# PSUM re-partitioning so the expert dot products read the token activations from PSUM, with the pipelined front stages moved onto the remaining banks

A Trainium2 kernel in raw Bass, reviewed for correctness before it was run.

## The reference

~~~python
import jax, jax.numpy as jnp
from jax import lax
import numpy as np
D_MODEL = 1024
BATCH = 1
SEQ = 1024
DEPTH = 1
N_HEADS = 8
QK_NOPE_DIM = 64
QK_ROPE_DIM = 32
QK_DIM = QK_NOPE_DIM + QK_ROPE_DIM
V_DIM = 64
Q_LORA = 256
KV_LORA = 256
ROPE_THETA = 10000.0
Q_BLOCK = 128
F_GROUPS = 4
F_GROUP_DIM = 128
F_DIM = F_GROUPS * F_GROUP_DIM
N_BRANCH = 2
IN_DIM = Q_LORA + KV_LORA + QK_ROPE_DIM + F_DIM + N_BRANCH * D_MODEL
SPLITS = (Q_LORA, Q_LORA + KV_LORA, Q_LORA + KV_LORA + QK_ROPE_DIM, Q_LORA + KV_LORA + QK_ROPE_DIM + F_DIM)
PEER_HEADS = 8
PEER_NKEYS = 128
PEER_EXPERTS = PEER_NKEYS * PEER_NKEYS
PEER_QDIM = 256
PEER_HALF = PEER_QDIM // 2
PEER_TOPK = 16
PEER_CHUNK = 128
DN_ALPHA = (2.0 * DEPTH) ** 0.25
DN_BETA = (8.0 * DEPTH) ** -0.25
LN_EPS = 1e-5
RMS_EPS = 1e-6
kernel_name = "hybrid_mla_fnet_peer_deepnorm_encoder"
def layer_norm(x, g, b):
    xf = x.astype(jnp.float32)
    mu = jnp.mean(xf, axis=-1, keepdims=True)
    var = jnp.mean(jnp.square(xf - mu), axis=-1, keepdims=True)
    y = (xf - mu) * lax.rsqrt(var + LN_EPS) * g.astype(jnp.float32) + b.astype(jnp.float32)
    return y.astype(x.dtype)
def rms_norm(x, g):
    xf = x.astype(jnp.float32)
    y = xf * lax.rsqrt(jnp.mean(jnp.square(xf), axis=-1, keepdims=True) + RMS_EPS) * g.astype(jnp.float32)
    return y.astype(x.dtype)
def rotary_tables(seq_len):
    pos = jnp.arange(seq_len, dtype=jnp.float32)
    inv = 1.0 / (ROPE_THETA ** (jnp.arange(0, QK_ROPE_DIM, 2, dtype=jnp.float32) / QK_ROPE_DIM))
    ang = pos[:, None] * inv[None, :]
    return jnp.cos(ang), jnp.sin(ang)
def apply_rope(x, cos, sin):
    xf = x.astype(jnp.float32)
    half = QK_ROPE_DIM // 2
    x1, x2 = xf[..., :half], xf[..., half:]
    return jnp.concatenate([x1 * cos - x2 * sin, x2 * cos + x1 * sin], axis=-1).astype(x.dtype)
def mla_branch(c_q, c_kv, k_rope_raw, q_norm_g, kv_norm_g, w_uq, w_uk, w_uv, w_o_attn, cos, sin):
    B, S, _ = c_q.shape
    q = (rms_norm(c_q, q_norm_g) @ w_uq).reshape(B, S, N_HEADS, QK_DIM) * (QK_DIM ** -0.5)
    q_nope = q[..., :QK_NOPE_DIM]
    q_rope = apply_rope(q[..., QK_NOPE_DIM:], cos[None, :, None, :], sin[None, :, None, :])
    c = rms_norm(c_kv, kv_norm_g)
    k_nope = (c @ w_uk).reshape(B, S, N_HEADS, QK_NOPE_DIM)
    v = (c @ w_uv).reshape(B, S, N_HEADS, V_DIM)
    k_rope = apply_rope(k_rope_raw, cos[None], sin[None])
    nb = S // Q_BLOCK
    qn_blocks = q_nope.reshape(B, nb, Q_BLOCK, N_HEADS, QK_NOPE_DIM).transpose(1, 0, 2, 3, 4)
    qr_blocks = q_rope.reshape(B, nb, Q_BLOCK, N_HEADS, QK_ROPE_DIM).transpose(1, 0, 2, 3, 4)
    def attend(blk):
        qn, qr = blk
        s = (jnp.einsum('bqhd,bkhd->bhqk', qn, k_nope, preferred_element_type=jnp.float32)
             + jnp.einsum('bqhr,bkr->bhqk', qr, k_rope, preferred_element_type=jnp.float32))
        p = jax.nn.softmax(s, axis=-1).astype(v.dtype)
        return jnp.einsum('bhqk,bkhd->bqhd', p, v)
    o = lax.map(attend, (qn_blocks, qr_blocks))
    o = o.transpose(1, 0, 2, 3, 4).reshape(B, S, N_HEADS * V_DIM)
    return o @ w_o_attn
def fourier_branch(z, w_fourier):
    B, S, _ = z.shape
    zf = z.astype(jnp.float32).reshape(B, S, F_GROUPS, F_GROUP_DIM)
    y = jnp.fft.fft2(zf, axes=(1, 3), norm='ortho').real
    return y.astype(z.dtype).reshape(B, S, F_DIM) @ w_fourier
def peer(x, w_q, keys, w_u, w_v):
    B, S, D = x.shape
    T = B * S
    xt = x.reshape(T, D)
    q = (xt @ w_q).reshape(T, PEER_HEADS, 2, PEER_HALF)
    s_half = jnp.einsum('thcd,hcnd->thcn', q, keys, preferred_element_type=jnp.float32)
    sv, si = lax.top_k(s_half, PEER_TOPK)
    cand = (sv[:, :, 0, :, None] + sv[:, :, 1, None, :]).reshape(T, PEER_HEADS, PEER_TOPK * PEER_TOPK)
    cv, ci = lax.top_k(cand, PEER_TOPK)
    ia = jnp.take_along_axis(si[:, :, 0], ci // PEER_TOPK, axis=-1)
    ib = jnp.take_along_axis(si[:, :, 1], ci % PEER_TOPK, axis=-1)
    expert = (ia * PEER_NKEYS + ib).reshape(T, PEER_HEADS * PEER_TOPK)
    gate = jax.nn.softmax(cv, axis=-1).reshape(T, PEER_HEADS * PEER_TOPK)
    nc = T // PEER_CHUNK
    hk = PEER_HEADS * PEER_TOPK
    def run(blk):
        xc, ec, gc = blk
        u = jnp.take(w_u, ec, axis=0)
        h = jnp.einsum('cd,ced->ce', xc, u, preferred_element_type=jnp.float32)
        a = (jax.nn.gelu(h, approximate=False) * gc).astype(x.dtype)
        return jnp.einsum('ce,ced->cd', a, jnp.take(w_v, ec, axis=0))
    y = lax.map(run, (xt.reshape(nc, PEER_CHUNK, D), expert.reshape(nc, PEER_CHUNK, hk), gate.reshape(nc, PEER_CHUNK, hk)))
    return y.reshape(B, S, D)
def setup_inputs(seed: int = 0) -> dict:
    key = jax.random.key(seed)
    ks = jax.random.split(key, 24)
    f32 = jnp.float32
    def nrm(k, shape, scale):
        return jax.random.normal(k, shape, f32) * scale
    L = DEPTH
    return {
        'x': nrm(ks[0], (BATCH, SEQ, D_MODEL), 1.0),
        'ln0_g': 1.0 + nrm(ks[1], (D_MODEL,), 0.02),
        'ln0_b': nrm(ks[2], (D_MODEL,), 0.02),
        'w_in': nrm(ks[3], (L, D_MODEL, IN_DIM), D_MODEL ** -0.5),
        'b_in': nrm(ks[4], (L, IN_DIM), 0.02),
        'q_norm_g': 1.0 + nrm(ks[5], (L, Q_LORA), 0.02),
        'kv_norm_g': 1.0 + nrm(ks[6], (L, KV_LORA), 0.02),
        'w_uq': nrm(ks[7], (L, Q_LORA, N_HEADS * QK_DIM), Q_LORA ** -0.5),
        'w_uk': nrm(ks[8], (L, KV_LORA, N_HEADS * QK_NOPE_DIM), KV_LORA ** -0.5),
        'w_uv': nrm(ks[9], (L, KV_LORA, N_HEADS * V_DIM), DN_BETA * KV_LORA ** -0.5),
        'w_o_attn': nrm(ks[10], (L, N_HEADS * V_DIM, D_MODEL), (N_HEADS * V_DIM) ** -0.5),
        'w_fourier': nrm(ks[11], (L, F_DIM, D_MODEL), DN_BETA * F_DIM ** -0.5),
        'w_out': nrm(ks[12], (L, D_MODEL, D_MODEL), DN_BETA * D_MODEL ** -0.5),
        'b_out': nrm(ks[13], (L, D_MODEL), 0.02),
        'ln1_g': 1.0 + nrm(ks[14], (L, D_MODEL), 0.02),
        'ln1_b': nrm(ks[15], (L, D_MODEL), 0.02),
        'peer_w_q': nrm(ks[16], (L, D_MODEL, PEER_HEADS * PEER_QDIM), D_MODEL ** -0.5),
        'peer_keys': nrm(ks[17], (L, PEER_HEADS, 2, PEER_NKEYS, PEER_HALF), PEER_HALF ** -0.5),
        'peer_w_u': nrm(ks[18], (L, PEER_EXPERTS, D_MODEL), D_MODEL ** -0.5),
        'peer_w_v': nrm(ks[19], (L, PEER_EXPERTS, D_MODEL), DN_BETA),
        'ln2_g': 1.0 + nrm(ks[20], (L, D_MODEL), 0.02),
        'ln2_b': nrm(ks[21], (L, D_MODEL), 0.02),
    }
def reference(x, ln0_g, ln0_b, w_in, b_in, q_norm_g, kv_norm_g, w_uq, w_uk, w_uv, w_o_attn, w_fourier,
              w_out, b_out, ln1_g, ln1_b, peer_w_q, peer_keys, peer_w_u, peer_w_v, ln2_g, ln2_b):
    B, S, D = x.shape
    cos, sin = rotary_tables(S)
    h = layer_norm(x, ln0_g, ln0_b)
    for l in range(DEPTH):
        p = h @ w_in[l] + b_in[l]
        c_q, c_kv, k_r, z_f, g_logits = jnp.split(p, SPLITS, axis=-1)
        y_a = mla_branch(c_q, c_kv, k_r, q_norm_g[l], kv_norm_g[l], w_uq[l], w_uk[l], w_uv[l], w_o_attn[l], cos, sin)
        y_f = fourier_branch(z_f, w_fourier[l])
        g = jax.nn.sigmoid(g_logits.astype(jnp.float32)).astype(h.dtype).reshape(B, S, N_BRANCH, D)
        m = g[:, :, 0, :] * y_a + g[:, :, 1, :] * y_f
        h = layer_norm(DN_ALPHA * h + (m @ w_out[l] + b_out[l]), ln1_g[l], ln1_b[l])
        h = layer_norm(DN_ALPHA * h + peer(h, peer_w_q[l], peer_keys[l], peer_w_u[l], peer_w_v[l]), ln2_g[l], ln2_b[l])
    return h
_drawn_inputs = setup_inputs
def setup_inputs(seed=0):
    import zlib
    import numpy as np
    out = dict(_drawn_inputs(seed))
    spreads = {}
    factors = {'b_in': 3.416, 'q_norm_g': 8.0, 'kv_norm_g': 8.0, 'ln2_g': 2.958, 'ln2_b': 2.748}
    for name, (base, spread) in spreads.items():
        noise = np.random.default_rng([zlib.crc32(name.encode()), seed]).standard_normal(out[name].shape)
        drawn = base * np.exp(spread * noise) if base else spread * noise
        out[name] = __import__('jax').numpy.asarray(drawn.astype(out[name].dtype))
    for name, factor in factors.items():
        out[name] = (out[name] * factor).astype(out[name].dtype)
    return out
~~~

## The kernel before

This version passed the check below.

Parts that the change does not touch are left out, as marked.

~~~python
import math
from contextlib import ExitStack
import concourse.bass as bass
import numpy as np
from concourse import mybir
D = 1024
S = 1024
H, NOPE, ROPE, VD = 8, 64, 32, 64
QK = NOPE + ROPE
LORA = 256
FG, FD = 4, 128
PH, NK, HALF, TOPK = 8, 128, 128, 16
P = 128
ALPHA = 2.0 ** 0.25
LN_EPS, RMS_EPS = 1e-5, 1e-6
KD = D // P
TT = S // P
TILES = 2
GROUP = TILES * P
GROUPS = S // GROUP
SLOTS = PH * TOPK
STEPS = TILES * SLOTS
BATCH = 8
AHEAD = 12
LEAD = 64
PAIRS = PH // 2
PSLOTS = SLOTS // PAIRS
NU = NV = 4
NAV = 2
NW = 4
NDFT = 4
WQ0, WM0, WO0, WP0 = 0, 4, 4 + 3 * KD, 4 + 4 * KD
CHUNKS = WP0 + 2 * PH
NEG = -3.0e38
# ... lines 35 to 41 left out
IDS = 3
# ... lines 43 to 47 left out
def layer_program(nc, x, lnp, w_lat, w_z, w_kr, b_lat, b_zT, b_krT, gqkv, w_uk, w_uv, b_gate, wstream,
                  peer_keys, peer_u, peer_v, ident_in, dft_seq, dft_ch, rope_tab, iota_in, altern_in, out):
    fp32, i32, u32 = mybir.dt.float32, mybir.dt.int32, mybir.dt.uint32
    ALU, ACT, AX = mybir.AluOpType, mybir.ActivationFunctionType, mybir.AxisListType.X
    ctx = ExitStack()
    with ctx:
        def sb(name, shape, dt=fp32):
            return ctx.enter_context(nc.sbuf_tensor(name, shape, dt))
        def sem(name):
            return ctx.enter_context(nc.semaphore(name))
        hres_d = nc.dram_tensor("hres_spill", [S, D], fp32).ap()
        hT_d = nc.dram_tensor("hT_spill", [P, KD, S], fp32).ap()
        cqT_d = nc.dram_tensor("cqT_spill", [P, 2, S], fp32).ap()
        yT_d = nc.dram_tensor("yT_spill", [P, FG, S], fp32).ap()
        KT = sb("KT", [P, H, S])
        V = sb("V", [P, TT, H * VD])
# ... lines 64 to 111 left out
        s2_flat = S2[:, :, :, :].rearrange("p t c n -> p t (c n)")
        probs, probsT = s2_flat[:, 0, 0:S], s2_flat[:, 0, S:2 * S]
        mT = s2_flat[:, 0, :].rearrange("p (c t) -> p c t", c=KD)
        qT_g = hT_g
        onehot = sb("onehot", [P, PSLOTS, TOPK])
        hT_all = rows
# ... lines 118 to 127 left out
        h_t = KT[:, 3:5, :]
        hres_t = KT[:, 5:7, :]
        blat = KT[:, 7, 0:512]
        x_t = hT_g[:, :, :].rearrange("p a b -> p (a b)").rearrange("p (t d) -> p t d", t=2)
        c_t = V[:, 0:2, :]
        cqT_all = V[:, 4:8, :].rearrange("p a b -> p (a b)").rearrange("p (c t) -> p c t", c=2)
        ckvT_all = keysT[:, :, :].rearrange("p a b -> p (a b)").rearrange("p (c t) -> p c t", c=2)
        rope_all = yo[:, 0, :]
        keys_sb = hT_g[:, :, :].rearrange("p a b -> p (a b)").rearrange("p (c d) -> p c d", c=2 * PH)
        y_part = h1_peer
        rope_tmp = prod[:, :, :].rearrange("p a b -> p (a b)")
        zsum = rope_tmp.rearrange("p (g c) -> p g c", g=FG)
        def ps(name, n):
            return ctx.enter_context(nc.psum_tensor(name, [P, n], fp32))
        acc = ps("acc", D)
        fA, fB = ps("fA", 1024), ps("fB", 1024)
        m0, m1 = ps("m0", 512), ps("m1", 512)
        banks = (fA[:, 0:512], fA[:, 512:1024], fB[:, 0:512], fB[:, 512:1024])
        cos_part, sin_part = acc[:, 0:512], acc[:, 512:1024]
        consts_in, ln0_in = sem("consts_in"), sem("ln0_in")
        x_in = [sem(f"x_in{i}") for i in range(2)]
        w_lat_in, w_z_in, w_kv_in, rope_in, keys_in, ln_in = (
            sem(n) for n in ("w_lat_in", "w_z_in", "w_kv_in", "rope_in", "keys_in", "ln_in"))
        dft_in = [sem(f"dft_in{i}") for i in range(NDFT)]
        var0, std0, h0_done, hres_made, hres_sum, h0T_ps, h0T_sb = (sem(n) for n in ("var0", "std0", "h0_done", "hres_made", "hres_sum", "h0T_ps", "h0T_sb"))
        hres_out = [sem(f"hres_out{i}") for i in range(2)]
        lat_ps, lat_ms, lat_rms, lat_done, latT_ps, latT_sb = (
            sem(n) for n in ("lat_ps", "lat_ms", "lat_rms", "lat_done", "latT_ps", "latT_sb"))
        z_ps, z_sb, kr_ps, kr_sb, kr_all = (sem(n) for n in ("z_ps", "z_sb", "kr_ps", "kr_sb", "kr_all"))
        k_ps, k_sb, v_ps, v_sb = (sem(n) for n in ("k_ps", "k_sb", "v_ps", "v_sb"))
        zc_ps, dft_used, y_mid, y_done = (sem(n) for n in ("zc_ps", "dft_used", "y_mid", "y_done"))
        z_sum = sem("z_sum")
        zc_sb = [sem(f"zc_sb{i}") for i in range(2)]
# ... lines 161 to 164 left out
        w_free = sem("w_free")
        q_ps, q_nope, q_rope, scores_ps, row_max, probs_sb, probsT_ps, probsT_sb, pv_ps = (
            sem(n) for n in ("q_ps", "q_nope", "q_rope", "scores_ps", "row_max", "probs_sb", "probsT_ps",
                             "probsT_sb", "pv_ps"))
        o_done, oT_ps, oT_sb = (sem(n) for n in ("o_done", "oT_ps", "oT_sb"))
        gates_sb, m_done = sem("gates_sb"), sem("m_done")
# ... lines 171 to 182 left out
        def tok(t):
            return slice(t * P, (t + 1) * P)
        def positive(v):
            return not isinstance(v, int) or v > 0
        def slot_of(g, i):
            return (g + 1, i - STEPS) if i >= STEPS else (g, i)
# ... lines 189 to 225 left out
        def _(pool):
            pool.wait_ge(ln0_in, 64)
            for i in range(TT):
                pool.wait_ge(h0_done, i + 1)
                if i >= 2:
                    pool.wait_ge(hres_out[i % 2], 16 * (i // 2))
                nc.gpsimd.tensor_scalar(hres_t[:, i % 2, :], h_t[:, i % 2, :], ALPHA, None, ALU.mult).then_inc(hres_made, 1)
                pool.wait_ge(hres_made, i + 1)
                nc.gpsimd.tensor_tensor(hres_t[:, i % 2, :], hres_t[:, i % 2, :], ln0[:, 2, :], ALU.add).then_inc(hres_sum, 1)
            pool.wait_ge(kr_sb, 2)
            for h in range(1, H):
# ... lines 237 to 266 left out
        def _(pe):
            mm = nc.tensor.matmul
            def tr(out_, in_):
                return nc.tensor.transpose(out_, in_, ident[:, :])
            for _ in range(NAV):
# ... lines 272 to 315 left out
            for n in range(TT * FG):
# ... lines 317 to 321 left out
                if positive(n - 3):
                    pe.wait_ge(zc_sb[n % 2], n // 2 - 1)
                mm(banks[n % 4][:, 0:2 * FD], zT[:, g, tok(tt)], dftc, start=True, stop=True).then_inc(zc_ps, 1)
            pe.wait_ge(w_kv_in, 32)
            pe.wait_ge(kr_sb, 2)
# ... lines 327 to 353 left out
            for g in range(FG):
                last = mm(m0[:, g:g + 1], zsum[:, g, :], altern[:, 0:1], start=True, stop=True)
            last.then_inc(y_mid, 1)
            pe.wait_ge(y_mid, 2)
            def chunk(g, c):
                pe.wait_ge(w_in_s[c % NW], g * (16 * CHUNKS // NW) + 16 * (c // NW + 1))
                return wring[:, c % NW, :]
            def front(g, m):
                for u in range(TILES * H):
                    a = A0 + A_PERIOD * u
                    qt, h = divmod(u, H)
                    if m == a and qt == 0:
                        c0 = WQ0 + 2 * (h // 4)
                        if h == 0:
# ... lines 368 to 379 left out
                        for k in range(2):
                            last = mm(m0[:, 0:GROUP], wring[:, (c0 + k) % NW, o:o + P], cqT_g[:, k, :],
                                      start=k == 0, stop=k == 1)
                        last.then_inc(q_ps, 1)
                        if h % 4 == 3:
                            pe.drain().then_inc(w_free, 1)
                            pe.drain().then_inc(w_free, 1)
                    if m == a + 2:
                        if qt == 0:
                            pe.wait_ge(q_nope, g * H + h + 1)
                            pe.wait_ge(q_rope, g * H + h + 1)
                        if positive(g * TILES * H + u):
                            pe.wait_ge(probs_sb, g * TILES * H + u)
                        if u == 0:
                            if positive(g * TILES):
                                pe.wait_ge(h1T_sb, g * TILES)
                        for half in range(2):
                            last = mm(fA[:, half * 512:(half + 1) * 512], qT_g[0:QK, h, tok(qt)],
                                      KT[0:QK, h, half * 512:(half + 1) * 512], start=True, stop=True)
                        last.then_inc(scores_ps, 1)
                    if m == a + 5:
                        pe.wait_ge(probs_sb, g * TILES * H + u + 1)
                        if positive(g * TILES * H + u):
                            pe.wait_ge(probsT_sb, g * TILES * H + u)
                        for k in range(TT):
                            last = tr(fB[:, tok(k)], probs[:, tok(k)])
                        last.then_inc(probsT_ps, 1)
                    if m == a + 7:
                        pe.wait_ge(probsT_sb, g * TILES * H + u + 1)
                        if h == 0:
                            if positive(g * TILES + qt):
                                pe.wait_ge(o_done, g * TILES + qt)
                        for k in range(TT):
                            last = mm(m1[:, h * VD:(h + 1) * VD], probsT[:, tok(k)], V[:, k, h * VD:(h + 1) * VD],
                                      start=k == 0, stop=k == TT - 1)
                        last.then_inc(pv_ps, 1)
                    if h == H - 1 and m == a + 9:
                        pe.wait_ge(o_done, g * TILES + qt + 1)
                        if positive(g * TILES + qt):
                            pe.wait_ge(oT_sb, g * TILES + qt)
                        for c in range(4):
                            last = tr(m0[:, tok(c)], o_sb[:, tok(c)])
                        last.then_inc(oT_ps, 1)
                for dc in range(KD):
                    a = M0 + M_PERIOD * dc
                    gb, yb = banks[dc % 2], banks[2 + dc % 2]
                    for j in range(2):
                        if m == a + 2 * j:
                            if dc == 0 and j == 0:
                                pe.wait_ge(hT_in, 16 + 16 * (g + 1))
                                pe.wait_ge(probsT_sb, (g + 1) * TILES * H)
                            if j == 0:
                                if positive(g * KD + dc - 1):
                                    pe.wait_ge(gates_sb, g * KD + dc - 1)
                            w = chunk(g, WM0 + 3 * dc + j)
                            for k in range(KD):
                                last = mm(gb[:, j * GROUP:(j + 1) * GROUP], w[:, tok(k)], hT_g[:, k, :],
                                          start=k == 0, stop=k == KD - 1)
                            last.then_inc(w_free, 1)
                    if m == a + 4:
                        if dc == 0:
                            pe.wait_ge(yT_in, 16 * (g + 1))
                            pe.wait_ge(oT_sb, (g + 1) * TILES)
                        if positive(g * KD + dc - 1):
                            pe.wait_ge(m_done, g * KD + dc - 1)
                        w = chunk(g, WM0 + 3 * dc + 2)
                        for j, src in ((0, oT), (1, yT_g)):
                            for k in range(4):
                                last = mm(yb[:, j * GROUP:(j + 1) * GROUP], w[:, tok(4 * j + k)], src[:, k, :],
                                          start=k == 0, stop=k == 3)
                        last.then_inc(w_free, 1)
                for k in range(KD):
                    if m == O0 + 2 * k:
                        if k == 0:
                            pe.wait_ge(m_done, (g + 1) * KD)
                        w = chunk(g, WO0 + k)
                        for t in range(TILES):
                            for half in range(2):
                                last = mm(banks[2 * t + half], mT[:, k, tok(t)], w[:, half * 512:(half + 1) * 512],
                                          start=k == 0, stop=k == KD - 1)
                        last.then_inc(w_free, 1)
                for t in range(TILES):
                    if m == L0 + 4 + 4 * t:
                        pe.wait_ge(h1_done, g * TILES + t + 1)
                        for k in range(KD):
                            last = tr((fA, fB)[t][:, tok(k)], h1_front[:, t, tok(k)])
                        last.then_inc(h1T_ps, 1)
                for qc in range(2 * PH):
                    a = K0 + K_PERIOD * qc
                    if m == a:
                        if qc == 0:
                            pe.wait_ge(h1T_sb, (g + 1) * TILES)
                            pe.wait_ge(oT_sb, (g + 1) * TILES)
                        if positive(g * 2 * PH + qc - 1):
                            pe.wait_ge(qc_sb, g * 2 * PH + qc - 1)
                        w = chunk(g, WP0 + qc)
                        for k in range(KD):
                            last = mm(m0[:, (qc % 2) * GROUP:(qc % 2 + 1) * GROUP], w[:, tok(k)], hT_g[:, k, :],
                                      start=k == 0, stop=k == KD - 1)
                        last.then_inc(w_free, 1)
                    if m == a + 3:
# ... lines 481 to 483 left out
                        for t in range(TILES):
                            last = mm(m1[:, (qc % 2) * GROUP + t * P:(qc % 2) * GROUP + (t + 1) * P],
                                      qcT[:, qc % 2, tok(t)], keysT[:, qc, :], start=True, stop=True)
                        last.then_inc(s_ps, 1)
            def dft(m):
                if m % 2 == 1 and m < 2 * TT * FG:
                    n = m // 2
                    g, tt = divmod(n, TT)
                    if tt == 0 and g > 0:
                        pe.wait_ge(y_done, g)
                    pe.wait_ge(dft_in[n % NDFT], 16 * (n // NDFT + 1))
                    for cs, part in enumerate((cos_part, sin_part)):
                        last = mm(part, zcs[:, tt, g, cs * FD:(cs + 1) * FD], dft_ring[:, n % NDFT, cs, :],
                                  start=tt == 0, stop=tt == TT - 1)
                    last.then_inc(dft_used, 1)
            def peer(g, i):
                g, i = slot_of(g, i)
                if i % SLOTS == 0:
                    pe.wait_ge(acc_free, g * TILES + i // SLOTS + 1)
                pe.wait_ge(scaled, NV + g * STEPS + i + 1)
                for k in range(KD):
                    last = mm(acc[:, tok(k)], av[:, i % NAV, tok(k)], ident[:, :], is_transpose=True,
                              start=i % SLOTS == 0 and k % 4 == 0, stop=i % SLOTS == SLOTS - 1, skip_group_check=True)
                last.then_inc(av_free, 1)
# ... lines 508 to 531 left out
        def _(dve):
            v = nc.vector
            def stats(n, src, var_ready):
# ... lines 535 to 538 left out
                dve.drain()
                v.tensor_scalar(sd[:, n, 0:1], mv[:, n, 1:2], LN_EPS, None, ALU.add).then_inc(var_ready, 1)
            def normalise(n, dst, src, std_ready, count, gamma, beta, done):
                v.scalar_tensor_tensor(out=dst, in0=src, scalar=mv[:, n, 0:1], in1=gamma, op0=ALU.subtract, op1=ALU.mult)
# ... lines 543 to 552 left out
            def latents(i):
# ... lines 554 to 556 left out
                c = c_t[:, i % 2, :]
                v.tensor_tensor(c, m0[:, :], blat, ALU.add).then_inc(lat_ms, 1)
                dve.drain()
                for j in range(2):
# ... lines 561 to 563 left out
                dve.drain()
                v.tensor_scalar(rq[:, 0:2], rq[:, 0:2], 1.0 / LORA, RMS_EPS, ALU.mult, ALU.add).then_inc(lat_rms, 1)
                dve.wait_ge(lat_rms, 2 * i + 2)
                v.reciprocal(rq[:, 0:2], rq[:, 2:4])
                dve.drain()
                v.tensor_scalar(c[:, 0:LORA], c[:, 0:LORA], rq[:, 0:1], None, ALU.mult)
                v.tensor_scalar(c[:, LORA:], c[:, LORA:], rq[:, 1:2], None, ALU.mult).then_inc(lat_done, 1)
            def stats0(i):
                dve.wait_ge(x_in[i % 2], 16 * (i // 2 + 1))
# ... lines 573 to 590 left out
            for half in range(2):
                cols = slice(half * 512, (half + 1) * 512)
                dve.wait_ge(kr_ps, half + 1)
                bank = (m0, m1)[half]
                v.scalar_tensor_tensor(out=rope_tmp[64:96, 0:512], in0=bank[64:96, :], scalar=bkr[64:96, 0:1],
# ... lines 596 to 599 left out
                v.tensor_tensor(KT[64:96, 0, cols], rope_tmp[64:96, 0:512], ybuf[64:96, 0:512],
                                ALU.add).then_inc(kr_sb, 1)
                dve.drain()
            for n in range(0, TT * FG, 2):
                tt, g = divmod(n, FG)
                dve.wait_ge(zc_ps, n + 1)
                v.tensor_copy(zcs[:, tt, g, :], banks[n % 4][:, 0:2 * FD]).then_inc(zc_sb[0], 1)
            dve.wait_ge(zc_sb[0], TT * FG // 2)
            dve.wait_ge(zc_sb[1], TT * FG // 2)
            v.reduce_sum(zsum, zcs[:, :, :, 0:FD].rearrange("p t g c -> p g c t"), AX).then_inc(z_sum, 1)
            dve.wait_ge(stored, 16)
            for i in range(TT):
                dve.wait_ge(v_ps, i + 1)
                v.tensor_copy(V[:, i, :], (m0, m1)[i % 2][:, :]).then_inc(v_sb, 1)
            for b in range(4):
                dve.wait_ge(keys_ps, b + 1)
                v.tensor_copy(keysT[:, 4 * b:4 * b + 4, :].rearrange("p a b -> p (a b)"),
                              (m0, m1)[b % 2][:, :]).then_inc(keys_sbuf, 1)
            dve.wait_ge(y_mid, 1)
            v.tensor_copy(ymid[:, :], m0[:, 0:FG]).then_inc(y_mid, 1)
            dve.drain()
            def topk(vals, val16, idx16):
# ... lines 622 to 630 left out
            def front(g, m):
                for u in range(TILES * H):
                    a = A0 + A_PERIOD * u
                    qt, h = divmod(u, H)
                    if m == a and qt == 0:
                        dve.wait_ge(q_ps, g * H + h + 1)
                        if h == 0:
                            dve.wait_ge(q_in, 32 * g + 32)
                        v.tensor_tensor(prod[64:96, 0, :], m0[64:96, 0:GROUP], rope_g[64:96, :], ALU.mult)
                        v.tensor_tensor(prod[64:96, 1, :], m0[96:128, 0:GROUP], rope_g[96:128, :], ALU.mult)
                        dve.drain()
                        v.tensor_tensor(qT_g[64:96, h, :], prod[64:96, 0, :], prod[64:96, 1, :],
                                        ALU.add).then_inc(q_rope, 1)
                        dve.drain()
                    if m == a + 2:
                        dve.wait_ge(scores_ps, g * TILES * H + u + 1)
                        v.reduce_max(nmax[:, u % 2:u % 2 + 1], fA[:, :], AX)
                        dve.drain()
                        v.tensor_scalar(nmax[:, u % 2:u % 2 + 1], nmax[:, u % 2:u % 2 + 1], -(QK ** -0.5), None,
                                        ALU.mult).then_inc(row_max, 1)
                    if m == a + 5:
                        dve.wait_ge(probsT_ps, g * TILES * H + u + 1)
                        if positive(g * TILES * H + u):
                            dve.wait_ge(pv_ps, g * TILES * H + u)
                        v.tensor_copy(probsT, fB[:, :]).then_inc(probsT_sb, 1)
                    if h == H - 1 and m == a + 8:
                        dve.wait_ge(pv_ps, g * TILES * H + u + 1)
                        if positive(g * TILES + qt):
                            dve.wait_ge(oT_ps, g * TILES + qt)
                        v.reciprocal(rrow[:, qt, :], rowsum[:, qt, :])
                        dve.drain()
                        v.tensor_tensor(o_sb[:, :].rearrange("p (h d) -> p h d", h=H),
                                        m1[:, :].rearrange("p (h d) -> p h d", h=H),
                                        rrow[:, qt, :].unsqueeze(2).to_broadcast([P, H, VD]),
                                        ALU.mult).then_inc(o_done, 1)
                for dc in range(KD):
                    if m == M0 + M_PERIOD * dc + 5:
                        dve.wait_ge(gates_sb, g * KD + dc + 1)
                        dve.wait_ge(w_free, used(g, WM0 + 3 * dc + 2))
                        v.tensor_tensor(prod[:, :, :].rearrange("p a b -> p (a b)"),
                                        sg[:, :, :].rearrange("p a b -> p (a b)"), banks[2 + dc % 2], ALU.mult)
                        dve.drain()
                        v.tensor_tensor(mT[:, dc, :], prod[:, 0, :], prod[:, 1, :], ALU.add).then_inc(m_done, 1)
                        dve.drain()
                for t in range(TILES):
                    if m == L0 + 4 * t:
                        if t == 0:
                            dve.wait_ge(w_free, used(g, WP0 - 1))
                            dve.wait_ge(hres_in, 16 * (g + 1))
                        v.tensor_tensor(h1_front[:, t, :], h1_front[:, t, :], (fA, fB)[t][:, :], ALU.add)
                        dve.drain()
                        stats(1, h1_front[:, t, :], var1)
                    if m == L0 + 4 * t + 2:
                        normalise(1, h1_front[:, t, :], h1_front[:, t, :], std1, g * TILES + t + 1,
                                  ln[:, 0, :], ln[:, 1, :], h1_done)
                retrieve(g, 0, m, T0, T_PERIOD)
            def retrieve(g, t, m, t0, period):
                for h in range(PH):
                    a = t0 + period * h
                    for c in range(2):
                        if m == a + c:
                            if c == 0:
                                dve.wait_ge(s_sb, g * 2 * PH + 2 * h + 2)
                                dve.nop(nofuse=True)
                            topk(S2[:, t, 2 * h + c, :], sv[:, t, 2 * h + c, :], si[:, t, 2 * h + c, :])
                    if m == a + 2:
                        dve.drain()
                        cand = S2[:, t, 2 * h:2 * h + 2, :].rearrange("p a b -> p (a b)")
                        v.tensor_tensor(cand.rearrange("p (i j) -> p i j", i=TOPK),
                                        sv[:, t, 2 * h, :].unsqueeze(2).to_broadcast([P, TOPK, TOPK]),
                                        sv[:, t, 2 * h + 1, :].unsqueeze(1).to_broadcast([P, TOPK, TOPK]), ALU.add)
                        dve.drain()
                        topk(cand, cv[:, t, h, :], ci[:, t, h, :])
                for q in range(PAIRS):
# ... lines 705 to 718 left out
                    for c in range(2):
                        if m == a + 1 + c:
# ... lines 721 to 724 left out
                            for h in range(2):
                                oh = onehot[:, h * TOPK:(h + 1) * TOPK, :]
                                number = sv[:, t, 2 * (2 * q + h) + c, :]
                                v.tensor_tensor(oh, oh, number.unsqueeze(1).to_broadcast([P, TOPK, TOPK]), ALU.mult)
                            dve.drain()
                            v.reduce_sum(cab[:, c, :], onehot[:, :, :], AX)
                    if m == a + 3:
                        dve.drain()
                        v.scalar_tensor_tensor(out=ids_peer[:, t, part], in0=cab[:, 0, :], scalar=float(NK),
                                               in1=cab[:, 1, :], op0=ALU.mult, op1=ALU.add).then_inc(handed, 1)
                        if q == 0:
                            v.tensor_copy(h1_peer[:, t, :], h1_front[:, t, :]).then_inc(h1_handed, 1)
                        dve.wait_ge(gexp_done, (g * TILES + t) * PAIRS + q + 1)
                        v.reduce_sum(gsum[:, :], gates, AX)
                        dve.drain()
                        v.reciprocal(gsum[:, :], gsum[:, :])
                        dve.drain()
                        v.tensor_tensor(gate_peer[:, t, part].rearrange("p (h k) -> p h k", h=2), gates,
                                        gsum[:, :].unsqueeze(2).to_broadcast([P, 2, TOPK]), ALU.mult)
                        dve.drain()
            def dot(g, i):
                g, i = slot_of(g, i)
                t = i // SLOTS
                dve.wait_ge(u_in[i % NU], g * (16 * STEPS // NU) + 16 * (i // NU + 1))
                row = u_rows[:, i % NU, :]
                b = i // BATCH % 2
                v.tensor_tensor_reduce(out=row, in0=row, in1=h1_peer[:, t, :], scale=1.0, scalar=0.0, op0=ALU.mult,
                                       op1=ALU.add, accum_out=dots[:, b, i % BATCH:i % BATCH + 1]).then_inc(u_free, 1)
            def coefs(g, k):
                g, i = slot_of(g, k * BATCH)
                k = i // BATCH
                dve.wait_ge(act_done, g * (STEPS // BATCH) + k + 1)
                if positive(g * STEPS + BATCH * (k - 1)):
                    dve.wait_ge(scaled, NV + g * STEPS + BATCH * (k - 1))
                t, s0 = divmod(k * BATCH, SLOTS)
                v.tensor_tensor(coef[:, k % 2, :], act_out[:, k % 2, :], gate_peer[:, t, s0:s0 + BATCH],
                                ALU.mult).then_inc(coef_done, 1)
            def finish(g, t):
                dve.wait_ge(y_ps, g * TILES + t + 1)
                v.scalar_tensor_tensor(out=ybuf[:, :], in0=h1_peer[:, t, :], scalar=ALPHA, in1=acc[:, :],
                                       op0=ALU.mult, op1=ALU.add).then_inc(acc_free, 1)
                dve.drain()
                stats(2, ybuf, var2)
# ... lines 768 to 770 left out
            def peer(g, m, last):
                if has_slot(g, m + LEAD + AHEAD, last):
                    dot(g, m + LEAD + AHEAD)
                if m % BATCH == 5 and has_slot(g, m + LEAD + BATCH, last):
                    coefs(g, (m + LEAD) // BATCH + 1)
            def dft(m):
                if m % (2 * TT) == 2 * TT - 1 and m < 2 * TT * FG:
                    g = m // (2 * TT)
                    dve.wait_ge(dft_used, TT * (g + 1))
# ... lines 780 to 784 left out
                    dve.drain()
                    v.tensor_tensor(y[:, 0:512], cos_part, ybuf[:, 0:512], ALU.add)
                    v.tensor_tensor(y[:, S - 1:S // 2:-1], cos_part[:, 1:512], ybuf[:, 1:512],
                                    ALU.subtract).then_inc(y_done, 1)
# ... lines 789 to 810 left out
        def _(act):
# ... lines 812 to 815 left out
            def load_queries(g):
                act.dma_start(cqT_g[:, :, :], cqT_d[:, :, bass.ds(g * GROUP, GROUP)]).then_inc(q_in, 16)
                act.dma_start(rope_g[64:128, :], rope_tab[:, bass.ds(g * GROUP, GROUP)]).then_inc(q_in, 16)
            def latent_cols(i):
                act.wait_ge(latT_ps, i + 1)
# ... lines 821 to 854 left out
            for n in range(1, TT * FG, 2):
                tt, g = divmod(n, FG)
                act.wait_ge(zc_ps, n + 1)
                s.activation(zcs[:, tt, g, :], banks[n % 4][:, 0:2 * FD], ACT.Copy).then_inc(zc_sb[1], 1)
            act.wait_ge(kr_sb, 2)
            for n in range(H):
# ... lines 861 to 874 left out
            def front(g, m):
                if m == 0 and positive(g):
                    act.wait_ge(handed, (g * TILES - 1) * PAIRS)
                    load_queries(g)
                for u in range(TILES * H):
                    a = A0 + A_PERIOD * u
                    qt, h = divmod(u, H)
                    if m == a and qt == 0:
                        act.wait_ge(q_ps, g * H + h + 1)
                        s.activation(qT_g[0:NOPE, h, :], m0[0:NOPE, 0:GROUP], ACT.Copy).then_inc(q_nope, 1)
                    if m == a + 3:
                        act.wait_ge(row_max, g * TILES * H + u + 1)
                        if positive(g * TILES * H + u):
                            act.wait_ge(probsT_ps, g * TILES * H + u)
                        s.activation(probs, fA[:, :], ACT.Exp, bias=nmax[:, u % 2:u % 2 + 1], scale=QK ** -0.5,
                                     accum_out=rowsum[:, qt, h:h + 1]).then_inc(probs_sb, 1)
                    if h == H - 1 and m == a + 10:
                        act.wait_ge(oT_ps, g * TILES + qt + 1)
                        s.activation(oT[:, :, tok(qt)], m0[:, :].rearrange("p (c t) -> p c t", c=4),
                                     ACT.Copy).then_inc(oT_sb, 1)
                if m == A0 + A_PERIOD * (TILES * H - 1) + 3:
                    act.wait_ge(scores_ps, (g + 1) * TILES * H)
                    act.dma_start(hT_g[:, :, :], hT_d[:, :, bass.ds(g * GROUP, GROUP)]).then_inc(hT_in, 16)
                if m == M0 - 3:
                    act.dma_start(yT_g, yT_d[:, :, bass.ds(g * GROUP, GROUP)]).then_inc(yT_in, 16)
                for dc in range(KD):
                    if m == M0 + M_PERIOD * dc + 3:
                        act.wait_ge(w_free, used(g, WM0 + 3 * dc + 1))
                        if positive(g * KD + dc):
                            act.wait_ge(m_done, g * KD + dc)
                        for j in range(2):
                            last = s.activation(sg[:, j, :], banks[dc % 2][:, j * GROUP:(j + 1) * GROUP], ACT.Sigmoid,
                                                bias=bg[:, j, dc:dc + 1])
                        last.then_inc(gates_sb, 1)
                if m == HAND1 + 2:
                    if positive(2 * g):
                        act.wait_ge(h1_handed, 2 * g)
                    act.dma_start(h1_front, hres_d[bass.ds(g * GROUP, GROUP), :].rearrange("(t p) d -> p t d", p=P)
                                  ).then_inc(hres_in, 16)
                for t in range(TILES):
                    if m == L0 + 4 * t + 1:
                        act.wait_ge(var1, g * TILES + t + 1)
                        s.activation(sd[:, 1, 1:2], sd[:, 1, 0:1], ACT.Sqrt).then_inc(std1, 1)
                    if m == L0 + 4 * t + 6:
                        act.wait_ge(h1T_ps, g * TILES + t + 1)
                        s.activation(hT_g[:, :, tok(t)], (fA, fB)[t][:, :].rearrange("p (k t) -> p k t", k=KD),
                                     ACT.Copy).then_inc(h1T_sb, 1)
                for qc in range(2 * PH):
                    a = K0 + K_PERIOD * qc
                    if m == a + 1:
                        act.wait_ge(w_free, used(g, WP0 + qc))
                        if positive(g * 2 * PH + qc - 1):
                            act.wait_ge(s_ps, g * 2 * PH + qc - 1)
                        s.activation(qcT[:, qc % 2, :], m0[:, (qc % 2) * GROUP:(qc % 2 + 1) * GROUP],
                                     ACT.Copy).then_inc(qc_sb, 1)
                    if m == a + 4:
                        act.wait_ge(s_ps, g * 2 * PH + qc + 1)
                        s.activation(S2[:, :, qc, :],
                                     m1[:, (qc % 2) * GROUP:(qc % 2 + 1) * GROUP].rearrange("p (t n) -> p t n", t=TILES),
                                     ACT.Copy).then_inc(s_sb, 1)
                gate_exp(g, 0, m, T0, T_PERIOD)
# ... lines 936 to 941 left out
            def gelu(g, k):
# ... lines 943 to 945 left out
                s.activation(act_out[:, k % 2, :], dots[:, k % 2, :], ACT.Gelu).then_inc(act_done, 1)
            def scale(g, i):
                g, i = slot_of(g, i)
                if i % BATCH == 0:
# ... lines 950 to 953 left out
                s.activation(av[:, i % NAV, :], v_rows[:, i % NV, :], ACT.Copy,
                             scale=coef[:, b, i % BATCH:i % BATCH + 1]).then_inc(scaled, 1)
            def evict(g, t):
                act.wait_ge(stored, 16 * (g * TILES + t) + 16)
                act.wait_ge(av_free, NAV + g * STEPS + (t + 1) * SLOTS)
                s.activation(ybuf[:, :], acc[:, :], ACT.Copy).then_inc(yT_sb, 1)
            def finish(g, t):
                act.wait_ge(var2, g * TILES + t + 1)
                s.activation(sd[:, 2, 1:2], sd[:, 2, 0:1], ACT.Sqrt).then_inc(std2, 1)
            def store(g, t):
                act.wait_ge(out_ready, g * TILES + t + 1)
                act.dma_start(out[bass.ds(g * GROUP + t * P, P), :], ybuf[:, :]).then_inc(stored, 16)
            def dft(m):
                n = m // 2 - 1 + NDFT
# ... lines 968 to 1009 left out
def kernel(**inputs):
# ... lines 1011 to 1049 left out
    arrays = {
# ... lines 1051 to 1071 left out
        "iota_in": np.tile(np.arange(TOPK, dtype=np.float32), (P, 1)),
# ... lines 1073 to 1076 left out
    for name, a in arrays.items():
        a = np.ascontiguousarray(a)
        feeds[f"in_{name}"] = a
        args.append(nc.dram_tensor(f"in_{name}", a.shape, mybir.dt.from_np(a.dtype), kind="ExternalInput").ap())
    args.append(nc.dram_tensor("out_h", (S, D), mybir.dt.float32, kind="ExternalOutput").ap())
# ... lines 1082 to 1085 left out
~~~

## The change

The PEER dot products read two SBUF operands per instruction, which makes VectorE share its second read interface with GpSimd while GpSimd is issuing gathers. This version copies each tile's `h1` once into a two-bank PSUM tensor `h1_ps`, and every `tensor_tensor_reduce` of that tile takes its second input from there. To free those banks, the two 512-column banks become one tensor `mB`. The branch, output-projection and `h1`-transpose stages use `fA` and `mB`, and in every group after the first the transposed probabilities share `fA` with the scores.

~~~diff
--- before.py
+++ after.py
@@ -139,11 +139,14 @@
         zsum = rope_tmp.rearrange("p (g c) -> p g c", g=FG)
         def ps(name, n):
             return ctx.enter_context(nc.psum_tensor(name, [P, n], fp32))
         acc = ps("acc", D)
-        fA, fB = ps("fA", 1024), ps("fB", 1024)
-        m0, m1 = ps("m0", 512), ps("m1", 512)
-        banks = (fA[:, 0:512], fA[:, 512:1024], fB[:, 0:512], fB[:, 512:1024])
+        fA, h1_ps, mB = ps("fA", 1024), ps("h1_ps", D), ps("mB", 1024)
+        m0, m1 = mB[:, 0:512], mB[:, 512:1024]
+        banks = (fA[:, 0:512], fA[:, 512:1024], h1_ps[:, 0:512], h1_ps[:, 512:1024])
+        fbanks = (fA[:, 0:512], fA[:, 512:1024], m0, m1)
+        def turned(g):
+            return h1_ps if isinstance(g, int) and g == 0 else fA
         cos_part, sin_part = acc[:, 0:512], acc[:, 512:1024]
         consts_in, ln0_in = sem("consts_in"), sem("ln0_in")
         x_in = [sem(f"x_in{i}") for i in range(2)]
         w_lat_in, w_z_in, w_kv_in, rope_in, keys_in, ln_in = (
@@ -392,8 +395,10 @@
                             pe.wait_ge(probs_sb, g * TILES * H + u)
                         if u == 0:
                             if positive(g * TILES):
                                 pe.wait_ge(h1T_sb, g * TILES)
+                        if u > 0 and turned(g) is fA:
+                            pe.wait_ge(probsT_sb, g * TILES * H + u)
                         for half in range(2):
                             last = mm(fA[:, half * 512:(half + 1) * 512], qT_g[0:QK, h, tok(qt)],
                                       KT[0:QK, h, half * 512:(half + 1) * 512], start=True, stop=True)
                         last.then_inc(scores_ps, 1)
@@ -401,9 +406,9 @@
                         pe.wait_ge(probs_sb, g * TILES * H + u + 1)
                         if positive(g * TILES * H + u):
                             pe.wait_ge(probsT_sb, g * TILES * H + u)
                         for k in range(TT):
-                            last = tr(fB[:, tok(k)], probs[:, tok(k)])
+                            last = tr(turned(g)[:, tok(k)], probs[:, tok(k)])
                         last.then_inc(probsT_ps, 1)
                     if m == a + 7:
                         pe.wait_ge(probsT_sb, g * TILES * H + u + 1)
                         if h == 0:
@@ -421,9 +426,9 @@
                             last = tr(m0[:, tok(c)], o_sb[:, tok(c)])
                         last.then_inc(oT_ps, 1)
                 for dc in range(KD):
                     a = M0 + M_PERIOD * dc
-                    gb, yb = banks[dc % 2], banks[2 + dc % 2]
+                    gb, yb = fbanks[dc % 2], fbanks[2 + dc % 2]
                     for j in range(2):
                         if m == a + 2 * j:
                             if dc == 0 and j == 0:
                                 pe.wait_ge(hT_in, 16 + 16 * (g + 1))
@@ -454,16 +459,16 @@
                             pe.wait_ge(m_done, (g + 1) * KD)
                         w = chunk(g, WO0 + k)
                         for t in range(TILES):
                             for half in range(2):
-                                last = mm(banks[2 * t + half], mT[:, k, tok(t)], w[:, half * 512:(half + 1) * 512],
+                                last = mm(fbanks[2 * t + half], mT[:, k, tok(t)], w[:, half * 512:(half + 1) * 512],
                                           start=k == 0, stop=k == KD - 1)
                         last.then_inc(w_free, 1)
                 for t in range(TILES):
                     if m == L0 + 4 + 4 * t:
                         pe.wait_ge(h1_done, g * TILES + t + 1)
                         for k in range(KD):
-                            last = tr((fA, fB)[t][:, tok(k)], h1_front[:, t, tok(k)])
+                            last = tr((fA, mB)[t][:, tok(k)], h1_front[:, t, tok(k)])
                         last.then_inc(h1T_ps, 1)
                 for qc in range(2 * PH):
                     a = K0 + K_PERIOD * qc
                     if m == a:
@@ -651,9 +656,9 @@
                     if m == a + 5:
                         dve.wait_ge(probsT_ps, g * TILES * H + u + 1)
                         if positive(g * TILES * H + u):
                             dve.wait_ge(pv_ps, g * TILES * H + u)
-                        v.tensor_copy(probsT, fB[:, :]).then_inc(probsT_sb, 1)
+                        v.tensor_copy(probsT, turned(g)[:, :]).then_inc(probsT_sb, 1)
                     if h == H - 1 and m == a + 8:
                         dve.wait_ge(pv_ps, g * TILES * H + u + 1)
                         if positive(g * TILES + qt):
                             dve.wait_ge(oT_ps, g * TILES + qt)
@@ -667,18 +672,18 @@
                     if m == M0 + M_PERIOD * dc + 5:
                         dve.wait_ge(gates_sb, g * KD + dc + 1)
                         dve.wait_ge(w_free, used(g, WM0 + 3 * dc + 2))
                         v.tensor_tensor(prod[:, :, :].rearrange("p a b -> p (a b)"),
-                                        sg[:, :, :].rearrange("p a b -> p (a b)"), banks[2 + dc % 2], ALU.mult)
+                                        sg[:, :, :].rearrange("p a b -> p (a b)"), fbanks[2 + dc % 2], ALU.mult)
                         dve.drain()
                         v.tensor_tensor(mT[:, dc, :], prod[:, 0, :], prod[:, 1, :], ALU.add).then_inc(m_done, 1)
                         dve.drain()
                 for t in range(TILES):
                     if m == L0 + 4 * t:
                         if t == 0:
                             dve.wait_ge(w_free, used(g, WP0 - 1))
                             dve.wait_ge(hres_in, 16 * (g + 1))
-                        v.tensor_tensor(h1_front[:, t, :], h1_front[:, t, :], (fA, fB)[t][:, :], ALU.add)
+                        v.tensor_tensor(h1_front[:, t, :], h1_front[:, t, :], (fA, mB)[t][:, :], ALU.add)
                         dve.drain()
                         stats(1, h1_front[:, t, :], var1)
                     if m == L0 + 4 * t + 2:
                         normalise(1, h1_front[:, t, :], h1_front[:, t, :], std1, g * TILES + t + 1,
@@ -745,11 +750,14 @@
             def dot(g, i):
                 g, i = slot_of(g, i)
                 t = i // SLOTS
                 dve.wait_ge(u_in[i % NU], g * (16 * STEPS // NU) + 16 * (i // NU + 1))
+                if i % SLOTS == 0:
+                    v.tensor_copy(h1_ps[:, :], h1_peer[:, t, :])
+                    dve.drain()
                 row = u_rows[:, i % NU, :]
                 b = i // BATCH % 2
-                v.tensor_tensor_reduce(out=row, in0=row, in1=h1_peer[:, t, :], scale=1.0, scalar=0.0, op0=ALU.mult,
+                v.tensor_tensor_reduce(out=row, in0=row, in1=h1_ps[:, :], scale=1.0, scalar=0.0, op0=ALU.mult,
                                        op1=ALU.add, accum_out=dots[:, b, i % BATCH:i % BATCH + 1]).then_inc(u_free, 1)
             def coefs(g, k):
                 g, i = slot_of(g, k * BATCH)
                 k = i // BATCH
@@ -902,9 +910,9 @@
                         act.wait_ge(w_free, used(g, WM0 + 3 * dc + 1))
                         if positive(g * KD + dc):
                             act.wait_ge(m_done, g * KD + dc)
                         for j in range(2):
-                            last = s.activation(sg[:, j, :], banks[dc % 2][:, j * GROUP:(j + 1) * GROUP], ACT.Sigmoid,
+                            last = s.activation(sg[:, j, :], fbanks[dc % 2][:, j * GROUP:(j + 1) * GROUP], ACT.Sigmoid,
                                                 bias=bg[:, j, dc:dc + 1])
                         last.then_inc(gates_sb, 1)
                 if m == HAND1 + 2:
                     if positive(2 * g):
@@ -916,9 +924,9 @@
                         act.wait_ge(var1, g * TILES + t + 1)
                         s.activation(sd[:, 1, 1:2], sd[:, 1, 0:1], ACT.Sqrt).then_inc(std1, 1)
                     if m == L0 + 4 * t + 6:
                         act.wait_ge(h1T_ps, g * TILES + t + 1)
-                        s.activation(hT_g[:, :, tok(t)], (fA, fB)[t][:, :].rearrange("p (k t) -> p k t", k=KD),
+                        s.activation(hT_g[:, :, tok(t)], (fA, mB)[t][:, :].rearrange("p (k t) -> p k t", k=KD),
                                      ACT.Copy).then_inc(h1T_sb, 1)
                 for qc in range(2 * PH):
                     a = K0 + K_PERIOD * qc
                     if m == a + 1:
~~~

## The check

The check is the build for the chip, then a run in the instruction-level simulator with its race detector on. The run must end, and the outputs must be finite and agree with the reference within bounds. The ways it can end:

A. it passes
B. a data race: two accesses to the same memory (SBUF, PSUM or DRAM) that nothing orders, a PSUM bank conflict among them
C. a semaphore race: a wait that different increments can meet, or an increment or clear that is not ordered with a wait and can change what the wait sees
D. deadlock or hang: instructions wait on each other for ever, whether the build finds the cycle, the simulator stops, or the run times out
E. NaN or inf turns up in an output or on the way
F. wrong values: finite, but they differ from the reference by more than the check allows
G. a read of memory that was never written or still holds another tile's data, or an access out of bounds
H. the build refuses the kernel: no space, an operand or instruction that the hardware rules do not allow, or a check of the builder such as low-precision accumulation
I. the chip stops the program with an error

## The review, before the run

**Bank budget.** `acc`, `fA`, `h1_ps` and `mB` take 2+2+2+2 = 8 banks, as before. `banks` still names the same four banks for setup. `m0` and `m1` become slices of `mB`; the visible uses index or rearrange them or, through `fbanks`, pass them whole, which views support.

**`fA` holding scores and transposed probabilities (g ≥ 1).** Unit u goes through these steps:
- Scores are written at a+2. DVE `reduce_max` and ACT `Exp` then read them.
- PE transposes into `fA` at a+5, after `pe.wait_ge(probs_sb, ...+u+1)`. That covers `Exp`, and through `row_max` it covers the max too.
- DVE copies out and raises `probsT_sb`.
- The next scores wait on the new `probsT_sb >= g*TILES*H + u`, which is exactly the copies through u-1.
- Unit 0 of a group follows `h1T_sb >= g*TILES`, so the last ACT read of `fA` is over.
- The M stage waits `probsT_sb >= (g+1)*TILES*H` before it writes `fA`.

All of these orderings close.

**Deadlock from the new wait.** PE must have issued transposes(u-1), at a(u-1)+5, before scores(u), at a(u-1)+A_PERIOD+2. That needs A_PERIOD ≥ 3; at 3 the ascending u loop still gives the right order. The constant is not shown. Sixteen units must end near M0, and M0 must follow a 64-step DFT phase, so about 4 is likely. DVE's copy(u-1) needs PV(u-2), which PE issues earlier.

**`mB` in M, O, L and K.**
- The first `yb` write to `m0` waits `oT_sb >= (g+1)*TILES`. That implies `o_done`, so `m1` is free for dc=1.
- Later dc wait `m_done >= g*KD+dc-1`, which frees the bank used two dc earlier.
- The output projection starts after `m_done >= (g+1)*KD`.
- The `h1` add waits for the last O-stage `w_free`. PE's transposes wait `h1_done`.
- K's first matmul waits `h1T_sb >= (g+1)*TILES`, so both halves of `mB` are evicted before `m0` and `m1` return to query and score work.

**`h1_ps` ownership.**
- Group 0's attention uses it through `turned(0)`. Its last PE write is ordered by `probsT_ps`, and its last reader is DVE itself.
- Dots for group 0 begin about 180 steps in, since LEAD+AHEAD = 76, well past attention.
- A loop-valued or nonzero `g` gives `fA`, and `fbanks` excludes `h1_ps`. From then on only DVE touches those two banks, so no PE or ACT bank conflict remains.

**Refresh of `h1_ps`.** The copy runs when `i % SLOTS == 0`, after `slot_of` has wrapped, so at slots 0 and 128 of every group. `h1_peer[:, t, :]` is handed in `retrieve`, and drains follow that write. `dve.drain()` separates the new copy from the first dot.

**Least trusted place.** Dot 127 reads `h1_ps`, and the copy for slot 128 overwrites it; the same happens from 255 to the next group's 0. No drain stands immediately before the copy, and the `u_in` wait only covers an older row. This is a write after a read on one in-order engine, so the data should be right. The file does drain after some similar reads, for example after the add that reads `prod`. A detector that flags this order would object wherever no front or retrieval drain falls between the two dots.

**Operand rules and numerics.** The dot has one SBUF and one PSUM input. The Trainium skill's PSUM page allows VectorE at most one PSUM tensor input and requires 4-byte writes; both hold in fp32. The arithmetic is unchanged. `h1_ps` is fully written before any dot reads it.

Chances: A 73%, B 13%, C 1%, D 5%, E 1%, F 3%, G 1%, H 3%, I 0%.

Forecast: A

## The result

The version failed with a data race.

~~~text
RaceCondition: Single-core race (core 0)
WRITE(h1_ps) without proper synchronization with prior op READ(h1_ps) which is DVE instruction #1408, but this WRITE is only synchronized with DVE instructions through #1403.
Prior Instruction I-16427 : DVE TENSOR_TENSOR_REDUCE wait:S[u_landed3]>=R[DVE_tmp_16418] out=[dt.float32@rows_set+3072:[[8192, 128], [1, 1024]], dt.float32@dots_set+15:[[16, 128], [1, 1]]] in=[dt.float32@rows_set+3072:[[8192, 128], [1, 1024]], dt.float32@h1_ps_set:[[1024, 128], [1, 1024]], 0, 1] isa_opcode=174 verify=True op_name=TENSOR_TENSOR_REDUCE rd1_en=True subdim=0 shape=CustomDveShape.TTSS imm2=0.0 row=1 perf_max=0 stateful=False 
Current Instruction I-16433 : DVE TensorCopy wait:S[u_landed0]>=R[DVE_tmp_16430] out=[dt.float32@h1_ps_set:[[1024, 128], [1, 1024]]] in=[dt.float32@hh_set+2048:[[4096, 128], [1, 1024]]] 
~~~

## The repair

A later version passed the same check. Against the failing version:

~~~diff
--- before.py
+++ after.py
@@ -746,18 +746,19 @@
                         dve.drain()
                         v.tensor_tensor(gate_peer[:, t, part].rearrange("p (h k) -> p h k", h=2), gates,
                                         gsum[:, :].unsqueeze(2).to_broadcast([P, 2, TOPK]), ALU.mult)
                         dve.drain()
             def dot(g, i):
                 g, i = slot_of(g, i)
                 t = i // SLOTS
                 dve.wait_ge(u_in[i % NU], g * (16 * STEPS // NU) + 16 * (i // NU + 1))
                 if i % SLOTS == 0:
+                    dve.drain()
                     v.tensor_copy(h1_ps[:, :], h1_peer[:, t, :])
                     dve.drain()
                 row = u_rows[:, i % NU, :]
                 b = i // BATCH % 2
                 v.tensor_tensor_reduce(out=row, in0=row, in1=h1_ps[:, :], scale=1.0, scalar=0.0, op0=ALU.mult,
                                        op1=ALU.add, accum_out=dots[:, b, i % BATCH:i % BATCH + 1]).then_inc(u_free, 1)
             def coefs(g, k):
                 g, i = slot_of(g, k * BATCH)
                 k = i // BATCH
~~~

## Why

The fault is in `dot`, at the refresh of `h1_ps`. When `i % SLOTS == 0` the code runs `v.tensor_copy(h1_ps[:, :], h1_peer[:, t, :])`. The dot just before it, for the last slot of the previous tile, has issued `v.tensor_tensor_reduce(out=row, in0=row, in1=h1_ps[:, :], ...)`. That instruction reads the whole of `h1_ps`, and the copy overwrites the whole of it. This is a write after a read on one engine.

At the boundary that the detector caught, nothing between the two makes the copy wait for the read. The only `dve.drain()` in the new lines stands after the copy, so it orders the copy before the first dot of the new tile. It does nothing for the last dot of the old tile. The wait that stands before the copy, on `u_in[i % NU]`, is for the landing of a gathered row. Whatever earlier dot it may order through the reuse of the row ring, it does not reach the dot of slot `i - 1`, which uses another row.

The message shows this pair.
- **Prior instruction.** It is a `TENSOR_TENSOR_REDUCE`. It waits on `u_landed3`, reads `rows_set+3072` and writes its sum to `dots_set+15`. With NU = 4 that is `i % NU == 3`. With BATCH = 8, element 15 means `b = 1` and `i % BATCH = 7`. Slots 127 and 255, the two that stand before a refresh, both fit.
- **Current instruction.** It is a `TensorCopy` into `h1_ps` that waits on `u_landed0`, which fits slot 128 or slot 0.
- **The gap.** The read is DVE instruction #1408, while the copy is ordered only behind DVE instructions through #1403. The five instructions #1404 to #1408 may therefore still be in flight as far as the detector can prove.

Before the change this hazard did not exist. Each dot read `h1_peer[:, t, :]` directly, so the tile boundary switched the address instead of refilling one buffer. The change made `h1_ps` a single buffer for both tiles of every group, with each refill but the first overwriting what the last dot of the tile before it reads.

The repair adds one line, a `dve.drain()` between the `u_in` wait and the copy, on refresh slots only. It makes VectorE finish the outstanding dots before the copy starts, so the read is complete before the write. That is a real order, not a suppression of the report. The version with it passed the same check, and the shown diff contains nothing else. So the bank moves, `turned`, `fbanks`, the new `probsT_sb` wait and the drain after the copy needed no alteration.

Two things are not settled. One is which boundary was caught. The copy reads `hh_set+2048` in a row of 4096 elements. If `h1_peer` is the second half of `hh`, that is `t = 0`, so slot 255 followed by slot 0 of the next group; the layout of `hh` is in lines left out. The other is which event ordered the copy behind #1403. It may be an earlier drain or the row-ring chain, and the parts that would tell are left out too.

## On a chip

Nothing shown settles whether a chip would be harmed. The Trainium skill's VectorE page measures stale data on trn2 for a same-engine read after a write with no semaphore, and warns that the pipeline flush is no visibility fence; it reports no measurement for a write that follows a read, as here. If the copy's writes did overtake the reads, the last dot of a tile would mix two tiles' activations, but no run shows that.

## The review in hindsight

The review named the cause and chose another letter. Its "Least trusted place" describes the failing pair exactly: "Dot 127 reads `h1_ps`, and the copy for slot 128 overwrites it; the same happens from 255 to the next group's 0. No drain stands immediately before the copy". It also noted that the `u_in` wait "only covers an older row".

The step that did not go far enough is "This is a write after a read on one in-order engine, so the data should be right." That answers whether the values come out right. The check also runs a race detector, which asks for a proven order. The review left B at 13% on the assumption that program order, or some drain in the surrounding stages, would satisfy it.

The printed code spoke against that. The front stage drains after the add that reads `prod`, which is the last read before the next unit overwrites `prod`. The M stage does the same after the add that raises `m_done`. The review cited this habit and gave it little weight. `peer` calls `dot` with no drain of its own on the path, so from the lines that could be seen nothing closed the suspicion.

The rest of its ordering arguments, on `fA`, `mB` and the ownership of `h1_ps`, were not contradicted: the repaired version passed with those lines unchanged.

## What to carry to other kernels

When operands that used to have separate addresses are staged through one shared buffer, look at both sides of each refill: the write must be ordered before the next readers and also after the last readers. A drain after the refill covers at most the first. In this check, program order on one engine did not count as an order for a write after a read, and a drain before the write did. A wait on a ring semaphore proves nothing about a reader that it has not been shown to reach.
